# A change to a kernel

A Trainium2 kernel in Tile. Each change is traced through the code before it is run; then its result is given, and at the end why.

## The inputs

From the reference program:

~~~python
D_MODEL = 1024
BATCH = 1
SEQ = 512
DEPTH = 2
GRID_W = 64
CTX_LEN = 256
Q_BLOCK = 128
ROPE_BASE = 10000.0
EPS = 1e-6
A_HEADS = 4
A_HD = 64
A_VD = 2 * A_HD
B_HEADS = 8
B_NOPE = 64
B_ROPE = 32
B_QK = B_NOPE + B_ROPE
B_VD = 64
B_QLORA = 384
B_KVLORA = 256
POOL_WINDOWS = (2, 4, 8, 16)
POOL_GROUP = 128
C_WIDTH = len(POOL_WINDOWS) * POOL_GROUP
D_WIDTH = 512
N_BRANCH = 4
BRANCH_W = 512
D_FF = 4 * D_MODEL
IN_SIZES = (2 * A_HEADS * A_HD, 2 * A_HEADS * A_HD, A_HEADS * A_VD,
            B_QLORA, B_KVLORA, B_ROPE,
            C_WIDTH,
            D_WIDTH, D_WIDTH, D_WIDTH,
            N_BRANCH * D_MODEL)
D_IN = sum(IN_SIZES)
kernel_name = 'hybrid_parallel_gated_diffusion_block'
_drawn_inputs = setup_inputs
def setup_inputs(seed: int = 0) -> dict:
    key = jax.random.key(seed)
    ks = jax.random.split(key, 26)
    f32 = jnp.float32
    def nrm(k, shape, scale):
        return jax.random.normal(k, shape, f32) * scale
    def gain(k, shape, noise=0.05):
        return 1.0 + nrm(k, shape, noise)
    return {
        'x': nrm(ks[0], (BATCH, SEQ, D_MODEL), 1.0),
        'c': nrm(ks[1], (BATCH, D_MODEL), 1.0),
        'ctx': nrm(ks[2], (BATCH, CTX_LEN, D_MODEL), 1.0),
        'c_ctx': nrm(ks[3], (D_MODEL,), 1.0),
        'w_mod': nrm(ks[4], (DEPTH, D_MODEL, 6 * D_MODEL), D_MODEL ** -0.5),
        'b_mod': nrm(ks[5], (DEPTH, 6 * D_MODEL), 0.02),
        'g_norm1': gain(ks[6], (DEPTH, D_MODEL)),
        'g_norm2': gain(ks[7], (DEPTH, D_MODEL)),
        'w_in': nrm(ks[8], (DEPTH, D_MODEL, D_IN), D_MODEL ** -0.5),
        'gq_a': gain(ks[9], (DEPTH, A_HD)),
        'gk_a': gain(ks[10], (DEPTH, A_HD)),
        'lam_a': nrm(ks[11], (DEPTH, 4, A_HD), 0.1),
        'g_sub_a': gain(ks[12], (DEPTH, A_VD)),
        'g_cq': gain(ks[13], (DEPTH, B_QLORA)),
        'w_uq': nrm(ks[14], (DEPTH, B_QLORA, B_HEADS * B_QK), B_QLORA ** -0.5),
        'g_ckv': gain(ks[15], (DEPTH, B_KVLORA)),
        'w_ukv': nrm(ks[16], (DEPTH, B_KVLORA, B_HEADS * (B_NOPE + B_VD)), B_KVLORA ** -0.5),
        'gq_b': gain(ks[17], (DEPTH, B_QK)),
        'gk_b': gain(ks[18], (DEPTH, B_QK)),
        'w_pool': nrm(ks[19], (DEPTH, len(POOL_WINDOWS), POOL_GROUP, POOL_GROUP), POOL_GROUP ** -0.5),
        's_pool': gain(ks[20], (DEPTH, C_WIDTH), 0.1),
        'w_conv': nrm(ks[21], (DEPTH, 3, D_WIDTH), 3 ** -0.5),
        'w_branch': nrm(ks[22], (DEPTH, N_BRANCH, BRANCH_W, D_MODEL), BRANCH_W ** -0.5),
        'w_o': nrm(ks[23], (DEPTH, D_MODEL, D_MODEL), D_MODEL ** -0.5),
        'w_ff1': nrm(ks[24], (DEPTH, D_MODEL, D_FF), D_MODEL ** -0.5),
        'w_ff2': nrm(ks[25], (DEPTH, D_FF, D_MODEL), D_FF ** -0.5),
    }
def setup_inputs(seed=0):
    import zlib
    import numpy as np
    out = dict(_drawn_inputs(seed))
    spreads = {}
    factors = {'gq_a': 8.0,
     'gk_a': 8.0,
     'lam_a': 3.855,
     'g_sub_a': 4.611,
     'g_cq': 8.0,
     'g_ckv': 8.0,
     'gq_b': 8.0,
     'gk_b': 8.0}
    for name, (base, spread) in spreads.items():
        noise = np.random.default_rng([zlib.crc32(name.encode()), seed]).standard_normal(out[name].shape)
        drawn = base * np.exp(spread * noise) if base else spread * noise
        out[name] = jnp.asarray(drawn.astype(out[name].dtype))
    for name, factor in factors.items():
        out[name] = (out[name] * factor).astype(out[name].dtype)
    return out
~~~

## The kernel

This version passes the check below. Parts that the changes do not touch are left out, as marked.

~~~python
import math
from contextlib import ExitStack
import concourse.bass as bass
import concourse.tile as tile
from concourse import mybir
from concourse.masks import make_identity
from concourse._compat import with_exitstack
F32 = mybir.dt.float32
F32R = mybir.dt.float32r
I32 = mybir.dt.int32
AF = mybir.ActivationFunctionType
ALU = mybir.AluOpType
AX = mybir.AxisListType
DEPTH = 2
CT = 256
T = 768
# ... lines 17 to 29 stand in the diff
    hpool = pool("h", 16)
    gpool = pool("g", 24)
    xpool = pool("x", 8)
    wrp = pool("wr", 2)
    wpl = pool("w", 6)
# ... lines 35 to 41 stand in the diff
    psp = pool("psp", 1, space=bass.MemoryType.PSUM)
    ptp = pool("ptp", 2, space=bass.MemoryType.PSUM)
    uid = [0]
    def nm(s):
        uid[0] += 1
        return f"{s}_{uid[0]}"
    def g_tile(shape=(128, T), n="g"):
        return gpool.tile(list(shape), F32R, tag="g", name=nm(n))
    def tmp(shape=(128, 800), n="tmp"):
        return tpool.tile(list(shape), F32, tag="tmp", name=nm(n))
# ... lines 52 to 65 stand in the diff
        else:
            hi = wpl.tile([128, n], F32R, tag="w", name=nm("wh"))
            lo = wpl.tile([128, n], F32R, tag="w", name=nm("wl"))
        S.activation(hi, raw, AF.Copy)
        V.tensor_tensor(out=lo, in0=raw, in1=hi, op=ALU.subtract)
        return hi, lo
    def split_to(hi, lo, src):
# ... lines 73 to 79 stand in the diff
        V.tensor_scalar(y.bitcast(I32), v.bitcast(I32), -0.5, 1597463007.0, op0=ALU.mult, op1=ALU.add)
        for _ in range(3):
            V.tensor_tensor(out=t, in0=y, in1=y, op=ALU.mult)
            V.scalar_tensor_tensor(out=h, in0=t, scalar=-0.5, in1=v, op0=ALU.mult, op1=ALU.mult)
            V.scalar_tensor_tensor(out=y, in0=h, scalar=1.5, in1=y, op0=ALU.add, op1=ALU.mult)
        return y
# ... lines 86 to 107 stand in the diff
        V.tensor_scalar(thv, thv, 0.5, 0.5, op0=ALU.mult, op1=ALU.add)
        V.tensor_tensor(out=silu, in0=silu, in1=thv, op=ALU.mult)
    def mod_bias(l, ch, nv):
        m = mods[l][:, 8 * ch:8 * ch + 8, 0:nv]
        V.tensor_tensor(out=m, in0=m, in1=col(l, C_BM + 8 * ch, 8).unsqueeze(2).to_broadcast([128, 8, nv]), op=ALU.add)
# ... lines 113 to 124 stand in the diff
            PE.transpose(pt[:, 2 * j:2 * j + 2], row[0:2, j * 128:(j + 1) * 128], ident[0:2, 0:2])
        V.tensor_tensor(out=mods[l][:, 8 * ch:8 * ch + 8, :], in0=pt.rearrange("p (a b) -> p a b", b=2),
                        in1=col(l, C_BM + 8 * ch, 8).unsqueeze(2).to_broadcast([128, 8, 2]), op=ALU.add)
    def mod_chunk(l, ch):
        nv = 2 if l < DEPTH - 1 or ch < 2 else 1
# ... lines 130 to 142 stand in the diff
                for j in range(4):
                    PE.transpose(pt[:, j * 128:(j + 1) * 128], acc[v][:, (4 * h + j) * 128:(4 * h + j + 1) * 128], ident)
# ... lines 145 to 153 stand in the diff
            for i, (w, a) in enumerate(((wh, ah), (wh, al), (wl, ah))):
                for c0, c1, _ in segs(full):
                    PE.matmul(ps[:, CT + c0:CT + c1], lhsT=w[:, kt, col0:col0 + 128], rhs=a[:, c0:c1],
                              start=(kt == 0 and i == 0), stop=(kt == n - 1 and i == 2))
    def acc_square(x_t, ss, first, full):
        c0 = 0 if full else CT
# ... lines 160 to 165 left out
    def modnorm(l, x_t, ss, c_g, m0, full):
        t0 = 0 if full else 2
# ... lines 168 to 181 left out
        V.tensor_tensor(out=dg[:, t0:6, :], in0=ident.unsqueeze(1).to_broadcast([128, n, 128]),
                        in1=r.unsqueeze(2).to_broadcast([128, n, 128]), op=ALU.mult)
        R = mm()
        for c0, c1, _ in segs(full):
            PE.matmul(R[:, CT + c0:CT + c1], lhsT=ones, rhs=dg[:, c0 // 128:c1 // 128, :].rearrange("p a b -> p (a b)"),
                      start=True, stop=True)
        res = []
        for d in range(8):
# ... lines 190 to 195 left out
            for c0, c1, v in segs(full):
                sh = mods[l][:, 8 * m0 + d, v:v + 1]
                S.activation(hi[:, c0:c1], t[:, c0:c1], AF.Identity, bias=sh)
                V.scalar_tensor_tensor(out=lo[:, c0:c1], in0=t[:, c0:c1], scalar=sh, in1=hi[:, c0:c1].bitcast(F32),
                                       op0=ALU.add, op1=ALU.subtract)
            res.append((hi, lo))
# ... lines 202 to 212 stand in the diff
            def bc(o, n):
                return rw[:, r0 + o:r0 + o + n].unsqueeze(1).to_broadcast([128, 6, n])
            V.tensor_tensor(out=TA[:, 2 * i], in0=ra[:, 0], in1=bc(0, 64), op=ALU.mult)
            V.tensor_tensor(out=TA[:, 2 * i + 1, :, 0:32], in0=ra[:, 1, :, 0:32], in1=bc(32, 32), op=ALU.mult)
            V.tensor_tensor(out=TA[:, 2 * i + 1, :, 32:64], in0=ra[:, 1, :, 32:64], in1=bc(0, 32), op=ALU.mult)
        for i, r0 in enumerate((R_GQB + 64, R_GKB + 64)):
            def bc(o, n):
                return rw[:, r0 + o:r0 + o + n].unsqueeze(1).to_broadcast([128, 6, n])
            V.tensor_tensor(out=TB[:, 2 * i], in0=rb[:, 0], in1=bc(0, 32), op=ALU.mult)
            V.tensor_tensor(out=TB[:, 2 * i + 1, :, 0:16], in0=rb[:, 1, :, 0:16], in1=bc(16, 16), op=ALU.mult)
            V.tensor_tensor(out=TB[:, 2 * i + 1, :, 16:32], in0=rb[:, 1, :, 16:32], in1=bc(0, 16), op=ALU.mult)
        V.tensor_tensor(out=gno, in0=rw[:, R_GQB:R_GQB + 64], in1=rw[:, R_GKB:R_GKB + 64], op=ALU.mult)
        sm = st()
        for i in range(2):
            a = R_LAM + 128 * i
            V.tensor_tensor(out=rw[:, a:a + 64], in0=rw[:, a:a + 64], in1=rw[:, a + 64:a + 128], op=ALU.mult)
            V.tensor_reduce(sm[:, i:i + 1], rw[:, a:a + 64], axis=AX.X, op=ALU.add)
        S.activation(sm[:, 2:4], sm[:, 0:2], AF.Exp)
        li = 0.8 - 0.6 * math.exp(-0.3 * l)
        V.tensor_scalar(neglam, sm[:, 3:4], sm[:, 2:3], -li, op0=ALU.subtract, op1=ALU.add)
    def tokmm(ps, off, n, h, w, tt, passes_w):
        nk = len(h)
        sl = slice(tt * 128, tt * 128 + 128)
        for kt in range(nk):
# ... lines 237 to 251 left out
        res = [(g_tile(n="qkh"), g_tile(n="qkl")) for _ in range(2)]
# ... lines 253 to 285 left out
    def a_v(l, h1, hp):
        w = chunk_w(l, 4 + hp)
        res = [[None, None], [None, None]]
        for hf, tl in enumerate(halves(False)):
# ... lines 290 to 292 left out
            for hd in range(2):
                v = g_tile((128, 3, 2, 128), "va")
                src = ps[:, :768].rearrange("p (n c) -> p n c", c=256)[:, :, hd * 128:(hd + 1) * 128]
# ... lines 296 to 298 left out
    def scores(qh, ql, kh, kl, pr, t, nk):
        ps = psp.tile([128, 1024], F32, tag="s", name=nm("sc"))
# ... lines 301 to 309 stand in the diff
        S.activation(e[:, :nk], ps[:, :nk], AF.Exp, bias=s_[:, i:i + 1], accum_out=s_[:, i + 2:i + 3])
        return e
    def a_attn(l, q, k, v, head, ydr):
        t0 = 2 if l == DEPTH - 1 else 0
        ob = xt_tile(F32, (128, 6, 128), "ob")
        ms = st(16)
        r1 = st(16)
        for t in range(t0, 6):
            nk = CT if t < 2 else T
# ... lines 319 to 325 stand in the diff
            V.tensor_scalar(s_[:, 5:6], s_[:, 2:3], s_[:, 4:5], neglam, op0=ALU.mult, op1=ALU.mult)
            V.scalar_tensor_tensor(out=es[0][:, :nk], in0=es[1][:, :nk], scalar=s_[:, 5:6], in1=es[0][:, :nk],
# ... lines 328 to 331 left out
            for b0 in range(0, nt, 3):
                bn = min(3, nt - b0)
                pt = pst(bn * 128)
# ... lines 335 to 338 left out
            po = pst(256)
            for kt in range(nt):
                rhs = v[kt // 3][:, kt % 3].rearrange("p a b -> p (a b)")
                PE.matmul(po, lhsT=ph[:, kt, :], rhs=rhs, start=(kt == 0), stop=False)
# ... lines 343 to 350 stand in the diff
        r = rsqrt(ms[:, t0:6], n, 1.0 / 128)
# ... lines 352 to 365 stand in the diff
            return x[:, t0:t0 + n, a:b].unsqueeze(2).to_broadcast([128, n, g, b - a])
        V.tensor_tensor(out=rbuf[:, :, :, 0:16], in0=u[:, :, :, 16:32], in1=tb(GS, 0, 16), op=ALU.mult)
        V.tensor_tensor(out=rbuf[:, :, :, 16:32], in0=u[:, :, :, 0:16], in1=tb(GS, 16, 32), op=ALU.mult)
        V.tensor_tensor(out=u, in0=u, in1=tb(GC, 0, 32), op=ALU.mult)
        V.tensor_tensor(out=dst, in0=u, in1=rbuf, op=ALU.add)
# ... lines 371 to 377 left out
        cq = [(g_tile(n="cqh"), g_tile(n="cql")) for _ in range(3)]
# ... lines 379 to 403 left out
        ckv = [(g_tile(n="ckvh"), g_tile(n="ckvl")) for _ in range(2)]
# ... lines 405 to 429 left out
    def b_q(l, cq, g):
# ... lines 431 to 436 left out
        res = [(g_tile(n="bqh"), g_tile(n="bql")) for _ in range(4)]
        for p in range(1 if last else 0, 3):
# ... lines 439 to 451 left out
            def rb(a, n):
# ... lines 453 to 456 left out
            rope_b_apply(qn[:, :, :, 64:96], rr[:, 0], 2, 4, 0, 2 * p, rr[:, 1])
            for h2 in range(2):
# ... lines 459 to 470 stand in the diff
            return hi[:, kt * 256:(kt + 1) * 256], lo[:, kt * 256:(kt + 1) * 256]
        res = [(g_tile(n="bkh"), g_tile(n="bkl")) for _ in range(2)]
        vt = [g_tile((128, 6, 2, 64), "bv") for _ in range(2)]
        for hf, tl in enumerate(halves(False)):
            ps = mm()
            for j, tt in enumerate(tl):
                tokmm(ps, j * 256, 256, ckv, w, tt, None)
            p3 = ps[:, :768].rearrange("p (a f) -> p a f", f=128)
            sq = tmp((128, 6, 64))
            S.activation(sq, p3[:, :, 0:64], AF.Square)
            ss = st(16)
            V.tensor_reduce(ss[:, 0:6], sq, axis=AX.X, op=ALU.add)
            r = rsqrt(ss, 6, 1.0 / 64)
            kn = tmp((128, 6, 96))
            V.tensor_tensor(out=kn[:, :, 0:64], in0=p3[:, :, 0:64], in1=r.unsqueeze(2).to_broadcast([128, 6, 64]), op=ALU.mult)
            V.tensor_tensor(out=kn[:, :, 0:64], in0=kn[:, :, 0:64], in1=gno.unsqueeze(1).to_broadcast([128, 6, 64]), op=ALU.mult)
            S.activation(kn[:, :, 64:96].rearrange("p (n h) f -> p n h f", h=2),
                         krope[:, 3 * hf:3 * hf + 3, :].unsqueeze(2).to_broadcast([128, 3, 2, 32]), AF.Copy)
            for hd in range(2):
                v4 = p3.rearrange("p (n h) f -> p n h f", h=2)[:, :, hd, 64:128]
                vv = vt[hd][:, 3 * hf:3 * hf + 3]
                split_to(vv[:, :, 0, :], vv[:, :, 1, :], v4)
            for hd in range(2):
                pt = pst(384)
                for j in range(3):
                    PE.transpose(pt[:96, j * 128:(j + 1) * 128], kn[:, 2 * j + hd, :], ident)
                split_to(res[hd][0][:96, hf * 384:(hf + 1) * 384], res[hd][1][:96, hf * 384:(hf + 1) * 384], pt[:96, :])
# ... lines 498 to 504 stand in the diff
            nt = nk // 128
            nb = (nt + 2) // 3
            ph = [xt_tile(F32R, (128, 3, 256), "ph") for _ in range(nb)]
# ... lines 508 to 514 stand in the diff
                for b in range(nb):
                    bn = min(3, nt - 3 * b)
                    pt = pst(bn * 128)
# ... lines 518 to 521 left out
            po = pst(256)
            for kt in range(nt):
                for i, b in enumerate((ph, pl)):
                    PE.matmul(po, lhsT=v[:, kt].rearrange("p a b -> p (a b)"), rhs=b[kt // 3][:, kt % 3, :],
# ... lines 526 to 533 stand in the diff
    def pad_segs(full, a, b):
        return ([(0, CT, a)] if full else []) + [(CT, T, b)]
    def pool_branch(l, h1, g, ydr):
        full = l < DEPTH - 1
        wh, wl = dunit(l, g)
        ps = mm()
        dense(ps, wh, wl, 0, h1, full)
# ... lines 541 to 551 stand in the diff
        while w < 2 ** (g + 1):
# ... lines 553 to 564 left out
            ers = (784 - sh,)
# ... lines 566 to 573 stand in the diff
            split_to(dh[:, c0:c1], dl[:, c0:c1], sv)
        ps2 = mm()
        hi, lo = wload(wpool[l, :, g * 128:(g + 1) * 128], 128)
        dense(ps2, hi.unsqueeze(1), lo.unsqueeze(1), 0, [(dh, dl)], full)
# ... lines 578 to 584 stand in the diff
        wh, wl = dunit(l, 12 + i)
        ps = mm()
# ... lines 587 to 589 left out
        wh, wl = dunit(l, 8 + i)
        ps = mm()
# ... lines 592 to 600 stand in the diff
        y = tmp()
# ... lines 602 to 604 left out
        V.scalar_tensor_tensor(out=y[:, lo_:769], in0=u[:, lo_ + 1:770], scalar=wc(1), in1=y[:, lo_:769], op0=ALU.mult, op1=ALU.add)
        V.scalar_tensor_tensor(out=y[:, lo_:769], in0=u[:, lo_ + 2:771], scalar=wc(2), in1=y[:, lo_:769], op0=ALU.mult, op1=ALU.add)
        wh, wl = dunit(l, 4 + i)
        ps = mm()
# ... lines 609 to 615 stand in the diff
        wh, wl = dunit(l, 16 + 8 * n + d)
        ps = mm()
        dense(ps, wh, wl, 0, h1, full)
        gt = pdp.tile([128, T], F32, tag="pd", name=nm("gt"))
# ... lines 620 to 638 stand in the diff
        c0 = 0 if full else CT
# ... lines 640 to 652 stand in the diff
        early = [(n, d) for n in order for d in range(8)][:NG[l]]
        fill = [lambda i=i: conv_branch(l, h1, i, ydr) for i in range(4)]
        fill += [lambda g=g: pool_branch(l, h1, g, ydr) for g in range(4)]
        fill += [lambda n=n, d=d: gate_unit(l, h1, n, d, gdr) for n, d in early]
# ... lines 657 to 666 stand in the diff
            k = a_qk(l, h1, hp, 1)
            v = a_v(l, h1, hp)
# ... lines 669 to 694 stand in the diff
            ys = []
            for k in range(4):
# ... lines 697 to 707 stand in the diff
                ys.append((yh, yl))
            for dp in range(4):
# ... lines 710 to 712 left out
                for dd in range(2):
# ... lines 714 to 720 stand in the diff
                    dense(ps, wbh, wbl, dd * 128, ys, full)
                    if ni == 0:
                        acc[d] = xt_tile(n="acc")
# ... lines 724 to 729 left out
                    if ni == 3:
                        mh = g_tile(n="mh")
# ... lines 732 to 737 stand in the diff
        ss = pdp.tile([128, T], F32, tag="pd", name=nm("ss"))
        for d in range(8):
            hi, lo = wload(wo[l, d], 1024)
# ... lines 741 to 747 stand in the diff
            acc_square(x_t, ss, d == 0, full)
            x_cur.append(x_t)
        h2 = modnorm(l, x_cur, ss, C_G2, 3, full)
        acts = {}
        def ff1(f):
            hi, lo = wload(wff1[l, f], 1024)
# ... lines 754 to 758 left out
            ah = g_tile(n="ah")
# ... lines 760 to 765 stand in the diff
            ps = mm()
            dense(ps, hi.rearrange("p (k c) -> p k c", c=128), lo.rearrange("p (k c) -> p k c", c=128), 0,
                  [acts[8 * c + k] for k in range(8)], full)
# ... lines 769 to 779 stand in the diff
            if c < 3:
                for f in range(2):
# ... lines 782 to 792 stand in the diff
        return np.asarray(i[k], dtype=np.float32)
# ... lines 794 to 820 left out
        row = np.repeat(np.arange(8, dtype=np.float32), 64)
# ... lines 822 to 839 left out
def build(nc, shapes):
# ... lines 841 to 847 stand in the diff
    import concourse.bacc as _bacc
# ... lines 849 to 855 left out
~~~

## The check

Each version is built for the chip and then run in the instruction-level simulator with its race detector on. The run must end, and the outputs must be finite and agree with the reference within bounds. A version can fail by a data race, a semaphore race, a deadlock, NaN or inf, wrong values, a read of memory that it has not written, or a refusal by the build. The simulator fills memory that was never written with NaN and refuses most reads of bytes that still belong to an earlier tile. Tile gives a tile its slot at its first write; tiles of one tag take their slots in the order in which the code first writes them, while other ready work may be reordered; a deadlock over slots is found when the kernel is built.

## Change 1, to the kernel above

~~~diff
--- before.py
+++ after.py
@@ -17,13 +17,270 @@
 EPS = 1e-6
 C_BM, C_G1, C_G2, C_SP, C_WC, C_GCQ, C_GCKV, C_GS, NCOL = 0, 48, 56, 64, 68, 80, 83, 85, 86
 R_GQA, R_GKA, R_GQB, R_GKB, R_LAM, NROW = 0, 64, 128, 224, 320, 576
+LEAD = ({'A': (0.0, 0.95)},) * 2
 NG = (32, 32)
 FS = ((1, 1, 4, 4, 4, 4, 4, 4, 4, 4, 4, 4, 4, 4, 4),) * 2
+class _Rec:
+    def __init__(self, plan, eng, real):
+        self.plan, self.eng, self.real = plan, eng, real
+    def __getattr__(self, meth):
+        def f(*a, **k):
+            self.plan.rec(self.eng, getattr(self.real, meth), meth, a, k)
+        return f
+class Plan:
+    ENG = ('PE', 'ACT', 'DVE', 'POOL', 'SP')
+    def __init__(self):
+        self.ops = []
+        self.keys = []
+        self.phase_ops = {}
+        self.base = 0.0
+        self.stream = 'B'
+    def rec(self, eng, fn, meth, a, k):
+        i = len(self.ops)
+        ap0 = k['out'] if 'out' in k else a[0]
+        outs = [ap0] + ([k['accum_out']] if k.get('accum_out') is not None else [])
+        ins = [x for x in a[(0 if 'out' in k else 1):] if isinstance(x, bass.AP)]
+        ins += [v for n, v in k.items() if n not in ('out', 'accum_out') and isinstance(v, bass.AP)]
+        cost = self.cost(eng, meth, outs[0], ins, k)
+        self.ops.append([eng, fn, a, k, cost, outs, ins])
+        self.keys.append(0.0)
+        self.phase_ops.setdefault(self.stream, []).append(i)
+    def flush(self, span=None, lead=None):
+        tot = {s: sum(self.ops[i][4] for i in o if self.ops[i][0] == 'PE') for s, o in self.phase_ops.items()}
+        all_ = sum(tot.values())
+        for s, o in self.phase_ops.items():
+            t = 0.0
+            f = all_ / max(tot[s], 1.0)
+            off, sc = (lead or {}).get(s, (0.0, 1.0))
+            for i in o:
+                self.keys[i] = self.base + off * all_ + sc * t * f
+                if self.ops[i][0] == 'PE':
+                    t += self.ops[i][4]
+        self.base += all_
+        self.phase_ops = {}
+        self.stream = 'B'
+    @staticmethod
+    def free(ap):
+        n = 1
+        for _, c in ap.ap[1:]:
+            n *= c
+        return n
+    def cost(self, eng, meth, out, ins, k):
+        n = self.free(out)
+        if eng == 'PE':
+            if meth == 'transpose':
+                return 109.0 if n > 64 else 60.0
+            if ins[0].dtype == F32R:
+                return n / 2.4 + 3 if n >= 256 else 4 * n / 2.4
+            return max(853.0, 4 * n / 2.4)
+        if eng == 'ACT':
+            psum = any(x.space == bass.MemoryType.PSUM for x in ins[:1])
+            c = 0.833 * n + (52 if psum else 94)
+            c += 93.0 * (len(ins) - 1) + (93.0 if k.get('accum_out') is not None else 0)
+            return c
+        if eng == 'DVE':
+            psum = any(x.space == bass.MemoryType.PSUM for x in ins) or out.space == bass.MemoryType.PSUM
+            if meth == 'tensor_reduce':
+                return 1.04 * self.free(ins[0]) + 69
+            if meth == 'reciprocal':
+                return 6.4 * n + 69
+            if meth == 'tensor_tensor':
+                return 1.04 * n + 69
+            if meth == 'scalar_tensor_tensor':
+                return 1.04 * n + 69 + 60 * (len(ins) - 2)
+            return (1.04 if psum else 0.52) * n + 69 + 60 * (len(ins) - 1)
+        if eng == 'POOL':
+            return 1.0 * n + 80
+        return 500.0
+    @staticmethod
+    def region(ap):
+        t = ap.tensor
+        dims = list(ap.ap)
+        if ap.space == bass.MemoryType.DRAM:
+            hi = ap.offset + sum((c - 1) * s for s, c in dims) + 1
+            return 0, 1, ap.offset, hi
+        pitch = 1
+        for d in t.shape[1:]:
+            pitch *= d
+        p0, f0 = divmod(ap.offset, pitch)
+        f1 = f0 + sum((c - 1) * s for s, c in dims[1:]) + 1
+        if ap.space == bass.MemoryType.PSUM:
+            f0, f1 = f0 // 512 * 512, (f1 + 511) // 512 * 512
+        return p0, p0 + dims[0][1], f0, f1
+    def order(self):
+        import heapq
+        ops, n = self.ops, len(self.ops)
+        preds = [set() for _ in range(n)]
+        acc = {}
+        tiles = {}
+        for i, (eng, fn, a, k, cost, outs, ins) in enumerate(ops):
+            touched = set()
+            for w, aps in ((0, ins), (1, outs)):
+                for ap in aps:
+                    t = ap.tensor
+                    if not hasattr(t, 'tag'):
+                        continue
+                    nm_ = t.name
+                    r = self.region(ap)
+                    ws, rs = acc.setdefault(nm_, ([], []))
+                    for (q0, q1, g0, g1, j) in ws:
+                        if q0 < r[1] and r[0] < q1 and g0 < r[3] and r[2] < g1 and j != i:
+                            preds[i].add(j)
+                    if w:
+                        for (q0, q1, g0, g1, j) in rs:
+                            if q0 < r[1] and r[0] < q1 and g0 < r[3] and r[2] < g1 and j != i:
+                                preds[i].add(j)
+                    if nm_ not in touched:
+                        touched.add(nm_)
+                        if nm_ not in tiles:
+                            dram = ap.space == bass.MemoryType.DRAM
+                            tiles[nm_] = [None if dram else t.tag, t.tag_meta.bufs if not dram else 0, i, 0]
+                        tiles[nm_][3] += 1
+                        if tiles[nm_][2] != i:
+                            preds[i].add(tiles[nm_][2])
+            for ap in ins:
+                if hasattr(ap.tensor, 'tag'):
+                    acc[ap.tensor.name][1].append((*self.region(ap), i))
+            for ap in outs:
+                if hasattr(ap.tensor, 'tag'):
+                    ws, rs = acc[ap.tensor.name]
+                    r = self.region(ap)
+                    if eng == 'PE':
+                        ws[:] = [x for x in ws if not (x[:4] == r)]
+                    ws.append((*r, i))
+        succ = [[] for _ in range(n)]
+        for i in range(n):
+            for j in preds[i]:
+                succ[j].append(i)
+        npred = [len(p) for p in preds]
+        tagq, tagfree, first = {}, {}, {}
+        optiles = [[] for _ in range(n)]
+        for nm_, (tag, bufs, f, c) in tiles.items():
+            if tag is None:
+                continue
+            if tag not in tagq:
+                tagq[tag] = []
+                tagfree[tag] = [0.0] * bufs
+            tagq[tag].append((f, nm_))
+            first.setdefault(f, []).append(nm_)
+        self.alloc = {i: [tiles[x][0] for x in v] for i, v in first.items()}
+        for tag in tagq:
+            tagq[tag].sort()
+            tagq[tag].reverse()
+        for i, (eng, fn, a, k, cost, outs, ins) in enumerate(ops):
+            s = set(ap.tensor.name for ap in outs + ins if hasattr(ap.tensor, 'tag'))
+            optiles[i] = [x for x in s if tiles[x][0] is not None]
+        left = {nm_: v[3] for nm_, v in tiles.items()}
+        lastuse = {}
+        ready_t = [0.0] * n
+        E = {e: j for j, e in enumerate(self.ENG)}
+        fut = [[] for _ in self.ENG]
+        rdy = [[] for _ in self.ENG]
+        tf = [0.0] * len(self.ENG)
+        dma_free = 0.0
+        res = []
+        def try_slots(i):
+            while first.get(i):
+                nm_ = first[i][-1]
+                tag = tiles[nm_][0]
+                q = tagq[tag]
+                if q[-1][1] != nm_ or not tagfree[tag]:
+                    return False
+                t = heapq.heappop(tagfree[tag])
+                ready_t[i] = max(ready_t[i], t)
+                q.pop()
+                first[i].pop()
+                if q and tagfree[tag]:
+                    wake.append(q[-1][0])
+            return True
+        wake = []
+        depok = [False] * n
+        def enqueue(i):
+            depok[i] = True
+            if try_slots(i):
+                heapq.heappush(fut[E[ops[i][0]]], (ready_t[i], i))
+        def drain():
+            while wake:
+                j = wake.pop()
+                if depok[j] and first.get(j):
+                    if try_slots(j):
+                        heapq.heappush(fut[E[ops[j][0]]], (ready_t[j], j))
+        for i in range(n):
+            if npred[i] == 0:
+                enqueue(i)
+        drain()
+        done = 0
+        while done < n:
+            best, be = None, -1
+            for e in range(len(self.ENG)):
+                if rdy[e]:
+                    c = tf[e]
+                elif fut[e]:
+                    c = max(tf[e], fut[e][0][0])
+                else:
+                    continue
+                if best is None or c < best:
+                    best, be = c, e
+            if be < 0:
+                stuck = [(t, q[-1]) for t, q in tagq.items() if q and not tagfree[t]]
+                raise RuntimeError(f'planner stuck at {done}/{n}: {stuck[:8]}')
+            while fut[be] and fut[be][0][0] <= best:
+                _, i = heapq.heappop(fut[be])
+                heapq.heappush(rdy[be], (self.keys[i], i))
+            _, i = heapq.heappop(rdy[be])
+            eng, cost = ops[i][0], ops[i][4]
+            start = best
+            tf[be] = start + cost
+            fin = start + cost
+            if eng == 'SP':
+                b = 4 * self.free(ops[i][5][0]) * ops[i][5][0].ap[0][1]
+                dma_free = max(dma_free, fin + 650) + b / 360.0
+                fin = dma_free + 900
+            res.append((start, i))
+            done += 1
+            for j in succ[i]:
+                je = ops[j][0]
+                if je == eng:
+                    lat = {'PE': 0.0, 'SP': 0.0}.get(eng, 60.0)
+                else:
+                    lat = 0.0 if eng == 'SP' else (360.0 if je == 'PE' else 180.0)
+                if fin + lat > ready_t[j]:
+                    ready_t[j] = fin + lat
+                npred[j] -= 1
+                if npred[j] == 0:
+                    enqueue(j)
+            for nm_ in optiles[i]:
+                lastuse[nm_] = max(lastuse.get(nm_, 0.0), fin)
+                left[nm_] -= 1
+                if left[nm_] == 0:
+                    tag = tiles[nm_][0]
+                    heapq.heappush(tagfree[tag], lastuse[nm_] + 150.0)
+                    if tagq[tag]:
+                        wake.append(tagq[tag][-1][0])
+            drain()
+        self.model_time = max(tf)
+        return res
+    def replay(self, tc):
+        res = sorted(self.order())
+        prev = {}
+        info = mybir.DependencyInfo(mybir.DependencyClass.NoSync, mybir.DependencyReason.DATA)
+        for _, i in res:
+            eng, fn, a, k = self.ops[i][:4]
+            ins = fn(*a, **k).ins
+            if eng in prev:
+                tc.add_manual_dep(ins, prev[eng][1], info, reason="engine order")
+            prev[eng] = (eng, ins.name)
+            for tag in self.alloc.get(i, ()):
+                if tag in prev and prev[tag][0] != eng:
+                    tc.add_manual_dep(ins, prev[tag][1], info, reason="slot order")
+                prev[tag] = (eng, ins.name)
 @with_exitstack
 def tile_block(ctx, tc, xT, ccol, wmod, cols, rows, wqkv, wcq, wckv, wuq, wukv, wpool,
                wdense, wbr, wo, wff1, wff2, rope_a, rope_b, edges, out):
     nc = tc.nc
-    V, S, PE = nc.vector, nc.scalar, nc.tensor
+    plan = Plan()
+    V, S, PE = _Rec(plan, 'DVE', nc.vector), _Rec(plan, 'ACT', nc.scalar), _Rec(plan, 'PE', nc.tensor)
+    G, SP = _Rec(plan, 'POOL', nc.gpsimd), _Rec(plan, 'SP', nc.sync)
     def pool(name, bufs=1, **kw):
         return ctx.enter_context(tc.tile_pool(name=name, bufs=bufs, **kw))
     cpool = pool("const")
@@ -35,7 +292,7 @@
     epool = pool("e", 3)
     tpool = pool("tmp", 4)
     pdp = pool("pd", 3)
-    stp = pool("st", 16)
+    stp = pool("st", 12)
     nwp = pool("nw", 2)
     dpool = pool("d", 1, space=bass.MemoryType.DRAM)
     pmm = pool("pmm", 2, space=bass.MemoryType.PSUM)
@@ -52,14 +309,16 @@
     def xt_tile(dt=F32, shape=(128, T), n="xx"):
         return xpool.tile(list(shape), dt, tag="x", name=nm(n))
     def st(n=16):
-        return stp.tile([128, n], F32, tag="st", name=nm("st"))
+        return stp.tile([128, n], F32, tag="st" + plan.stream, name=nm("st"))
     def mm():
         return pmm.tile([128, 1024], F32, tag="mm", name=nm("mm"))
     def pst(cols_):
+        if plan.stream == 'B':
+            return mm()[:, 0:cols_]
         return ptp.tile([128, cols_], F32, tag="pt", name=nm("pst"))
     def wload(src, n, in_g=False):
         raw = wrp.tile([128, n], F32, tag="wr", name=nm("wr"))
-        nc.sync.dma_start(raw, src)
+        SP.dma_start(raw, src)
         if in_g:
             hi = g_tile((128, n), "wgh")
             lo = g_tile((128, n), "wgl")
@@ -73,7 +332,7 @@
         S.activation(hi, src, AF.Copy)
         V.tensor_tensor(out=lo, in0=src, in1=hi, op=ALU.subtract)
     def rsqrt(ss, n, scale):
-        nw = nwp.tile([128, 4, 32], F32, tag="nw", name=nm("nw"))
+        nw = nwp.tile([128, 4, 16], F32, tag="nw" + plan.stream, name=nm("nw"))
         v, y, t, h = (nw[:, i, :n] for i in range(4))
         for a, b, s_ in ([(0, n, scale)] if isinstance(scale, float) else scale):
             V.tensor_scalar(nw[:, 0, a:b], ss[:, a:b], s_, EPS, op0=ALU.mult, op1=ALU.add)
@@ -86,22 +345,22 @@
     ident = cpool.tile([128, 128], F32, name="ident")
     make_identity(nc, ident)
     ones = cpool.tile([128, 128], F32, name="ones")
-    nc.gpsimd.memset(ones, 1.0)
+    G.memset(ones, 1.0)
     ctile = cpool.tile([128, DEPTH, NCOL], F32, name="ctile")
-    nc.sync.dma_start(ctile, cols)
+    SP.dma_start(ctile, cols)
     TA = cpool.tile([128, 4, 6, 64], F32, name="TA")
     TB = cpool.tile([128, 4, 6, 32], F32, name="TB")
     gno = cpool.tile([128, 64], F32, name="gno")
     neglam = cpool.tile([128, 1], F32, name="neglam")
     krope = cpool.tile([128, 6, 32], F32, name="krope")
     edge = cpool.tile([128, 4, 2, 8], F32, name="edge")
-    nc.sync.dma_start(edge, edges)
+    SP.dma_start(edge, edges)
     mods = [cpool.tile([128, 48, 2], F32, name=f"mod{l}") for l in range(DEPTH)]
     def col(l, c, n=1):
         return ctile[:, l, c:c + n]
     silu = cpool.tile([128, 8, 2], F32, name="silu")
     def make_silu():
-        nc.sync.dma_start(silu, ccol)
+        SP.dma_start(silu, ccol)
         th = st(16)
         thv = th.rearrange("p (a b) -> p a b", b=2)
         S.activation(thv, silu, AF.Tanh, scale=0.5)
@@ -113,12 +372,12 @@
     def mod_chunk_pe(l, ch):
         ps = mm()
         for kt in range(8):
-            raw = wrp.tile([128, 1024], F32, tag="wr", name=nm("wm"))
-            nc.sync.dma_start(raw, wmod[l, kt * 128:(kt + 1) * 128, ch * 1024:(ch + 1) * 1024])
+            raw = wpl.tile([128, 1024], F32, tag="w", name=nm("wm"))
+            SP.dma_start(raw, wmod[l, kt * 128:(kt + 1) * 128, ch * 1024:(ch + 1) * 1024])
             for h in range(2):
                 PE.matmul(ps[0:2, h * 512:(h + 1) * 512], lhsT=silu[:, kt, :], rhs=raw[:, h * 512:(h + 1) * 512],
                           start=(kt == 0), stop=(kt == 7))
-        row = wpl.tile([128, 1024], F32, tag="w", name=nm("mrow"))
+        row = wrp.tile([128, 1024], F32, tag="wr", name=nm("mrow"))
         S.activation(row[0:2, :], ps[0:2, :], AF.Copy)
         pt = pst(16)
         for j in range(8):
@@ -130,13 +389,15 @@
         acc = [wpl.tile([128, 1024], F32, tag="w", name=nm("macc")) for _ in range(nv)]
         for kt in range(8):
             raw = wrp.tile([128, 1024], F32, tag="wr", name=nm("wm"))
-            nc.sync.dma_start(raw, wmod[l, kt * 128:(kt + 1) * 128, ch * 1024:(ch + 1) * 1024])
+            SP.dma_start(raw, wmod[l, kt * 128:(kt + 1) * 128, ch * 1024:(ch + 1) * 1024])
             for v in range(nv):
                 if kt == 0:
                     V.tensor_scalar(acc[v], raw, silu[:, kt, v:v + 1], None, op0=ALU.mult)
                 else:
                     V.scalar_tensor_tensor(out=acc[v], in0=raw, scalar=silu[:, kt, v:v + 1], in1=acc[v],
                                            op0=ALU.mult, op1=ALU.add)
+            if kt < 7:
+                yield
         for v in range(nv):
             for h in range(2):
                 pt = pst(512)
@@ -145,9 +406,18 @@
                 V.tensor_reduce(mods[l][:, 8 * ch + 4 * h:8 * ch + 4 * h + 4, v],
                                 pt.rearrange("p (a b) -> p a b", b=128), axis=AX.X, op=ALU.add)
         mod_bias(l, ch, nv)
+        yield
+    modq = []
+    def mod_step(n=1):
+        for _ in range(n):
+            while modq:
+                if next(modq[0], 0) == 0:
+                    modq.pop(0)
+                    continue
+                break
     def segs(full):
         return ([(0, CT, 1)] if full else []) + [(CT, T, 0)]
-    def dense(ps, wh, wl, col0, acts, full, wcols=128):
+    def dense(ps, wh, wl, col0, acts, full):
         n = len(acts)
         for kt in range(n):
             ah, al = acts[kt]
@@ -202,11 +472,11 @@
         return res
     def tables(l):
         rw = tmp((128, NROW), "rw")
-        nc.sync.dma_start(rw, rows[l:l + 1, :].partition_broadcast(128))
+        SP.dma_start(rw, rows[l:l + 1, :].partition_broadcast(128))
         ra = tmp((128, 2, 6, 64), "ra")
-        nc.sync.dma_start(ra, rope_a)
+        SP.dma_start(ra, rope_a)
         rb = tmp((128, 2, 6, 32), "rb")
-        nc.sync.dma_start(rb, rope_b)
+        SP.dma_start(rb, rope_b)
         V.tensor_scalar(rw[:, R_GQA:R_GQA + 64], rw[:, R_GQA:R_GQA + 64], 0.125, None, op0=ALU.mult)
         V.tensor_scalar(rw[:, R_GQB:R_GQB + 96], rw[:, R_GQB:R_GQB + 96], float(96 ** -0.5), None, op0=ALU.mult)
         for i, r0 in enumerate((R_GQA, R_GKA)):
@@ -301,9 +571,9 @@
         for i, (a, b) in enumerate(((qh, kh), (qh, kl), (ql, kh))):
             for c0, c1 in ((0, min(nk, 512)), (512, nk)):
                 if c1 > c0:
-                    ins = PE.matmul(ps[:, c0:c1], lhsT=a[pr, t * 128:t * 128 + 128], rhs=b[pr, c0:c1],
-                                    start=(i == 0), stop=(i == 2))
-        return ps, ins.ins
+                    PE.matmul(ps[:, c0:c1], lhsT=a[pr, t * 128:t * 128 + 128], rhs=b[pr, c0:c1],
+                              start=(i == 0), stop=(i == 2))
+        return ps
     def softmax_exp(ps, nk, s_, i):
         V.tensor_reduce(s_[:, i:i + 1], ps[:, :nk], axis=AX.X, op=ALU.max, negate=True)
         e = epool.tile([128, T], F32, tag="e", name=nm("e"))
@@ -319,7 +589,7 @@
             s_ = st(16)
             es = []
             for j in range(2):
-                ps, _ = scores(q[0], q[1], k[0], k[1], slice(64 * j, 64 * j + 64), t, nk)
+                ps = scores(q[0], q[1], k[0], k[1], slice(64 * j, 64 * j + 64), t, nk)
                 es.append(softmax_exp(ps, nk, s_, j))
             V.reciprocal(s_[:, 4:5], s_[:, 3:4])
             V.reciprocal(r1[:, t:t + 1], s_[:, 2:3])
@@ -343,8 +613,7 @@
                 PE.matmul(po, lhsT=pl[:, kt, :], rhs=rhs, start=False, stop=(kt == nt - 1))
             S.activation(ob[:, t, :], po[:, 128:256], AF.Copy)
             V.tensor_tensor(out=ob[:, t, :], in0=po[:, 0:128], in1=ob[:, t, :], op=ALU.add)
-            jk = tmp((128, 128))
-            S.activation(jk, ob[:, t, :], AF.Square, accum_out=ms[:, t:t + 1])
+            S.activation(po[:, 128:256], ob[:, t, :], AF.Square, accum_out=ms[:, t:t + 1])
         n = 6 - t0
         V.tensor_tensor(out=ms[:, t0:6], in0=ms[:, t0:6], in1=r1[:, t0:6], op=ALU.mult)
         V.tensor_tensor(out=ms[:, t0:6], in0=ms[:, t0:6], in1=r1[:, t0:6], op=ALU.mult)
@@ -352,14 +621,14 @@
         V.tensor_tensor(out=r, in0=r, in1=r1[:, t0:6], op=ALU.mult)
         V.tensor_tensor(out=ob[:, t0:6, :], in0=ob[:, t0:6, :], in1=r.unsqueeze(2).to_broadcast([128, n, 128]), op=ALU.mult)
         li = 0.8 - 0.6 * math.exp(-0.3 * l)
-        yt = tmp()
+        yt = xt_tile(n="yt")
         for b0 in range(t0, 6, 3 if t0 == 0 else 2):
             bn = 3 if t0 == 0 else 2
             pt = pst(bn * 128)
             for b in range(bn):
                 PE.transpose(pt[:, b * 128:(b + 1) * 128], ob[:, b0 + b, :], ident)
             V.tensor_scalar(yt[:, b0 * 128:(b0 + bn) * 128], pt, col(l, C_GS), 1.0 - li, op0=ALU.mult, op1=ALU.mult)
-        nc.scalar.dma_start(ydr[0][head][:, t0 * 128:T], yt[:, t0 * 128:T])
+        SP.dma_start(ydr[0][head][:, t0 * 128:T], yt[:, t0 * 128:T])
     def rope_b_apply(dst, u, n, g, tab, t0, rbuf):
         GC, GS = TB[:, 2 * tab], TB[:, 2 * tab + 1]
         def tb(x, a, b):
@@ -459,12 +728,12 @@
                 pt = pst(512)
                 for hh in range(2):
                     for j in range(2):
-                        ins = PE.transpose(pt[:96, hh * 256 + j * 128:hh * 256 + (j + 1) * 128], qn[:, j, 2 * h2 + hh, :], ident)
+                        PE.transpose(pt[:96, hh * 256 + j * 128:hh * 256 + (j + 1) * 128], qn[:, j, 2 * h2 + hh, :], ident)
                 for hh in range(2):
                     q_ = res[2 * h2 + hh]
                     split_to(q_[0][:96, p * 256:(p + 1) * 256], q_[1][:96, p * 256:(p + 1) * 256],
                              pt[:96, hh * 256:(hh + 1) * 256])
-        return res, ins.ins
+        return res
     def b_kv(l, ckv, hp):
         hi, lo = wload(wukv[l, hp // 2, :, (hp % 2) * 512:(hp % 2 + 1) * 512], 512)
         def w(kt):
@@ -498,7 +767,7 @@
         return res, vt
     def b_attn(l, q, k, v, head, ydr):
         t0 = 1 if l == DEPTH - 1 else 0
-        yt = tmp()
+        yt = xt_tile(n="yt")
         hs = slice((head % 2) * 64, (head % 2) * 64 + 64)
         for pr in range(t0, 3):
             nk = CT if pr == 0 else T
@@ -508,7 +777,7 @@
             pl = [xt_tile(F32R, (128, 3, 256), "pl") for _ in range(nb)]
             for j in range(2):
                 s_ = st(16)
-                ps, gate = scores(q[0], q[1], k[0], k[1], slice(0, 96), 2 * pr + j, nk)
+                ps = scores(q[0], q[1], k[0], k[1], slice(0, 96), 2 * pr + j, nk)
                 e = softmax_exp(ps, nk, s_, 0)
                 V.reciprocal(s_[:, 4:5], s_[:, 2:3])
                 V.tensor_scalar(e[:, :nk], e[:, :nk], s_[:, 4:5], None, op0=ALU.mult)
@@ -526,8 +795,7 @@
                               start=(kt == 0 and i == 0), stop=(kt == nt - 1 and i == 1))
             S.activation(yt[:, pr * 256:(pr + 1) * 256], po, AF.Copy)
         for i in range(2):
-            nc.scalar.dma_start(ydr[1][head // 2][i, hs, t0 * 256:T], yt[64 * i:64 * i + 64, t0 * 256:T])
-        return gate
+            SP.dma_start(ydr[1][head // 2][i, hs, t0 * 256:T], yt[64 * i:64 * i + 64, t0 * 256:T])
     def dunit(l, ct):
         hi, lo = wload(wdense[l, ct], 1024)
         return hi.rearrange("p (k c) -> p k c", c=128), lo.rearrange("p (k c) -> p k c", c=128)
@@ -541,11 +809,11 @@
         s_ = pdp.tile([128, 800], F32, tag="pd", name=nm("pool"))
         lo_ = 0 if full else 272
         if full:
-            nc.gpsimd.memset(s_[:, 0:8], 0.0)
-            nc.gpsimd.memset(s_[:, 264:280], 0.0)
+            G.memset(s_[:, 0:8], 0.0)
+            G.memset(s_[:, 264:280], 0.0)
         else:
-            nc.gpsimd.memset(s_[:, 272:280], 0.0)
-        nc.gpsimd.memset(s_[:, 792:800], 0.0)
+            G.memset(s_[:, 272:280], 0.0)
+        G.memset(s_[:, 792:800], 0.0)
         for c0, c1, o in pad_segs(full, 8, 280):
             S.activation(s_[:, o:o + c1 - c0], ps[:, CT + c0:CT + c1], AF.Copy)
         w, end = 1, 800
@@ -566,8 +834,8 @@
         for e0 in ers:
             eR = s_[:, e0:e0 + 8]
             V.tensor_tensor(out=eR, in0=eR, in1=edge[:, g, 1, :], op=ALU.mult)
-        dh = xt_tile(F32R, n="dh")
-        dl = xt_tile(F32R, n="dl")
+        dh = wpl.tile([128, T], F32R, tag="w", name=nm("dh"))
+        dl = wpl.tile([128, T], F32R, tag="w", name=nm("dl"))
         for c0, c1, o in pad_segs(full, 8 - sh, 280 - sh):
             sv = s_[:, o:o + c1 - c0]
             V.scalar_tensor_tensor(out=sv, in0=sv, scalar=1.0 / w, in1=ps[:, CT + c0:CT + c1], op0=ALU.mult, op1=ALU.subtract)
@@ -578,7 +846,7 @@
         c0 = 0 if full else CT
         y = tmp()
         S.activation(y[:, c0:T], ps2[:, CT + c0:1024], AF.Copy, scale=col(l, C_SP + g))
-        nc.scalar.dma_start(ydr[2][g][:, c0:T], y[:, c0:T])
+        SP.dma_start(ydr[2][g][:, c0:T], y[:, c0:T])
     def conv_branch(l, h1, i, ydr):
         full = l < DEPTH - 1
         c0 = 0 if full else CT
@@ -592,9 +860,9 @@
         dense(ps, wh, wl, 0, h1, full)
         u = pdp.tile([128, 800], F32, tag="pd", name=nm("cu"))
         if full:
-            nc.gpsimd.memset(u[:, 0:1], 0.0)
-        nc.gpsimd.memset(u[:, 257:258], 0.0)
-        nc.gpsimd.memset(u[:, 770:771], 0.0)
+            G.memset(u[:, 0:1], 0.0)
+        G.memset(u[:, 257:258], 0.0)
+        G.memset(u[:, 770:771], 0.0)
         for a, b, o in pad_segs(full, 1, 258):
             V.tensor_tensor(out=u[:, o:o + b - a], in0=ps[:, CT + a:CT + b], in1=px[:, a:b], op=ALU.mult)
         lo_ = 0 if full else 257
@@ -609,7 +877,7 @@
         dense(ps, wh, wl, 0, h1, full)
         for a, b, o in pad_segs(full, 0, 257):
             V.tensor_tensor(out=y[:, o:o + b - a], in0=ps[:, CT + a:CT + b], in1=y[:, o:o + b - a], op=ALU.mult)
-            nc.scalar.dma_start(ydr[3][i][:, a:b], y[:, o:o + b - a])
+            SP.dma_start(ydr[3][i][:, a:b], y[:, o:o + b - a])
     def gate_unit(l, h1, n, d, gdr):
         full = l < DEPTH - 1
         c0 = 0 if full else CT
@@ -620,19 +888,18 @@
         S.activation(gt[:, c0:], ps[:, CT + c0:1024], AF.Tanh, scale=0.5)
         if gdr is None:
             return gt
-        nc.scalar.dma_start(gdr[n][d][:, c0:], gt[:, c0:])
-    E = mybir.EngineType
-    ctx.enter_context(tc.manual_schedule(engines={E.SP}))
+        SP.dma_start(gdr[n][d][:, c0:], gt[:, c0:])
     make_silu()
-    for ch in (1, 0):
-        mod_chunk_pe(0, ch)
+    tables(0)
     x_cur = []
     ss = pdp.tile([128, T], F32, tag="pd", name="ss0")
     for d in range(8):
         x_t = xt_tile()
-        nc.sync.dma_start(x_t, xT[d])
+        SP.dma_start(x_t, xT[d])
         acc_square(x_t, ss, d == 0, True)
         x_cur.append(x_t)
+    for ch in (1, 0):
+        mod_chunk_pe(0, ch)
     x_src = [xT[d] for d in range(8)]
     for l in range(DEPTH):
         full = l < DEPTH - 1
@@ -640,13 +907,12 @@
         ydr = [[dpool.tile([2, 128, T] if n == 1 else [128, T], F32, tag=f"y{l}{n}{k}", name=f"y{l}{n}{k}") for k in range(4)]
                for n in range(4)]
         gdr = [[dpool.tile([128, T], F32, tag=f"g{l}{n}{k}", name=f"g{l}{n}{k}") for k in range(8)] for n in range(4)]
-        tables(l)
         h1 = modnorm(l, x_cur, ss, C_G1, 0, True)
         if l > 0:
             x_src = []
             for d in range(8):
                 dt_ = dpool.tile([128, T], F32, tag=f"xs{l}{d}", name=f"xs{l}{d}")
-                nc.scalar.dma_start(dt_[:, c0:T], x_cur[d][:, c0:T])
+                SP.dma_start(dt_[:, c0:T], x_cur[d][:, c0:T])
                 x_src.append(dt_)
         x_cur = []
         order = (1, 0, 2, 3)
@@ -657,10 +923,12 @@
         nfill = len(fill)
         slots = FS[l]
         def do_fill(i):
-            with tc.high_priority(offset=-20000):
-                while fill and (nfill - len(fill)) < nfill * sum(slots[:i + 1]) / sum(slots):
-                    fill.pop(0)()
-        step = 0
+            while fill and (nfill - len(fill)) < nfill * sum(slots[:i + 1]) / sum(slots):
+                fill.pop(0)()
+                mod_step()
+        if full:
+            modq.extend([mod_chunk(l, ch) for ch in range(2, 6)])
+        plan.flush()
         qkv = []
         for hp in range(2):
             q = a_qk(l, h1, hp, 0)
@@ -669,26 +937,24 @@
             qkv += [(q[0], k[0], v[0]), (q[1], k[1], v[1])]
             do_fill(hp)
         for h in range(4):
+            plan.stream = 'A'
             a_attn(l, *qkv[h], h, ydr)
+            plan.stream = 'B'
             do_fill(2 + h)
-            if l == 0:
-                mod_chunk(0, 2 + h)
         cq, ckv = b_latent(l, h1)
         do_fill(6)
         for g in range(2):
-            if g == 0:
-                q, gate = b_q(l, cq, g)
-            else:
-                with tc.issue_after(gate):
-                    q, gate = b_q(l, cq, g)
+            q = b_q(l, cq, g)
             for i in range(2):
-                with tc.issue_after(gate):
-                    k, v = b_kv(l, ckv, 2 * g + i)
+                k, v = b_kv(l, ckv, 2 * g + i)
                 do_fill(7 + 4 * g + 2 * i)
+                plan.stream = 'A'
                 for hd in range(2):
-                    gate = b_attn(l, q[2 * i + hd], k[hd], v[hd], 4 * g + 2 * i + hd, ydr)
+                    b_attn(l, q[2 * i + hd], k[hd], v[hd], 4 * g + 2 * i + hd, ydr)
+                plan.stream = 'B'
                 do_fill(8 + 4 * g + 2 * i)
         do_fill(99)
+        plan.flush(lead=LEAD[l])
         acc = [None] * 8
         mrg = [None] * 8
         for ni, n in enumerate(order):
@@ -697,11 +963,11 @@
                 yr = tmp()
                 if n == 1:
                     y2 = tmp()
-                    nc.sync.dma_start(yr[:, c0:T], ydr[n][k][0, :, c0:T])
-                    nc.sync.dma_start(y2[:, c0:T], ydr[n][k][1, :, c0:T])
+                    SP.dma_start(yr[:, c0:T], ydr[n][k][0, :, c0:T])
+                    SP.dma_start(y2[:, c0:T], ydr[n][k][1, :, c0:T])
                     V.tensor_tensor(out=yr[:, c0:T], in0=yr[:, c0:T], in1=y2[:, c0:T], op=ALU.add)
                 else:
-                    nc.sync.dma_start(yr[:, c0:T], ydr[n][k][:, c0:T])
+                    SP.dma_start(yr[:, c0:T], ydr[n][k][:, c0:T])
                 yh = g_tile(n="yh")
                 yl = g_tile(n="yl")
                 split_to(yh[:, c0:], yl[:, c0:], yr[:, c0:T])
@@ -714,7 +980,7 @@
                     d = 2 * dp + dd
                     if (n, d) in early:
                         gt = pdp.tile([128, T], F32, tag="pd", name=nm("gt"))
-                        nc.sync.dma_start(gt[:, c0:], gdr[n][d][:, c0:])
+                        SP.dma_start(gt[:, c0:], gdr[n][d][:, c0:])
                     else:
                         gt = gate_unit(l, h1, n, d, None)
                     ps = mm()
@@ -732,6 +998,8 @@
                         ml = g_tile(n="ml")
                         split_to(mh[:, c0:], ml[:, c0:], acc[d][:, c0:])
                         mrg[d] = (mh, ml)
+        mod_step(99)
+        plan.flush()
         m2 = st(16)
         nv = 2 if full else 1
         V.tensor_scalar(m2.rearrange("p (a b) -> p a b", b=2)[:, :, 0:nv], mods[l][:, 16:24, 0:nv], 0.5, None, op0=ALU.mult)
@@ -741,7 +1009,7 @@
             ps = mm()
             dense(ps, hi.rearrange("p (k c) -> p k c", c=128), lo.rearrange("p (k c) -> p k c", c=128), 0, mrg, full)
             x_t = xt_tile()
-            nc.sync.dma_start(x_t[:, c0:], x_src[d][:, c0:T])
+            SP.dma_start(x_t[:, c0:], x_src[d][:, c0:T])
             for a, b, v_ in segs(full):
                 V.scalar_tensor_tensor(out=x_t[:, a:b], in0=ps[:, CT + a:CT + b], scalar=m2[:, 2 * d + v_:2 * d + v_ + 1],
                                        in1=x_t[:, a:b], op0=ALU.mult, op1=ALU.add)
@@ -760,6 +1028,7 @@
             al = g_tile(n="al")
             split_to(ah[:, c0:], al[:, c0:], a[:, c0:T])
             acts[f] = (ah, al)
+            mod_step()
         ss = None if not full else pdp.tile([128, T], F32, tag="pd", name=nm("ss"))
         def ff2(c, d):
             hi, lo = wload(wff2[l, c, d], 1024)
@@ -769,11 +1038,15 @@
             for a, b, v_ in segs(full):
                 V.scalar_tensor_tensor(out=x_cur[d][:, a:b], in0=ps[:, CT + a:CT + b], scalar=mods[l][:, 40 + d, v_:v_ + 1],
                                        in1=x_cur[d][:, a:b], op0=ALU.mult, op1=ALU.add)
+            mod_step()
             if c == 3:
                 if full:
                     acc_square(x_cur[d], ss, d == 0, True)
                 else:
-                    nc.scalar.dma_start(out[d], x_cur[d][:, CT:])
+                    SP.dma_start(out[d], x_cur[d][:, CT:])
+        if full:
+            tables(l + 1)
+            modq.extend([mod_chunk(l + 1, ch) for ch in range(6)])
         for f in range(8):
             ff1(f)
         for c in range(4):
@@ -782,11 +1055,11 @@
                     ff1(8 * (c + 1) + f)
             for d in range(8):
                 ff2(c, d)
-                if full and c < 3 and d in (3, 7):
-                    mod_chunk(1, 2 * c + d // 4)
             if c < 3:
                 for f in range(2, 8):
                     ff1(8 * (c + 1) + f)
+        plan.flush()
+    plan.replay(tc)
 def _prep(i):
     import numpy as np
     def A(k):
@@ -841,7 +1114,7 @@
     import concourse.tile as _tile
     args = [nc.dram_tensor(f"in_{k}_dram", list(shapes[k]), F32, kind="ExternalInput").ap() for k in _ORDER]
     o = nc.dram_tensor("out_0_dram", [8, 128, 512], F32, kind="ExternalOutput").ap()
-    with _tile.TileContext(nc) as tc:
+    with _tile.TileContext(nc, schedule_with_timeline_sim=True) as tc:
         tile_block(tc, *args, o)
 def kernel(**inputs):
     import numpy as _np
~~~

### Trace

1. Hunks, in order.
- New `LEAD`, `_Rec`, `Plan`: engine calls are recorded, list-scheduled against a model of dependencies and slots, then emitted by `replay` with manual edges. `V, S, PE, G, SP` become recorders.
- `stp` goes from 16 to 12 bufs, and its tag splits into `stA`/`stB`.
- `pst` in stream B returns `mm()[:, 0:cols_]` (tag "mm", 2 bufs of 2 banks).
- `nw` becomes [128,4,16] with tags `nwA`/`nwB`.
- memsets and loads go through `G`/`SP`; every `nc.scalar.dma_start` moves to SP.
- `mod_chunk_pe`: `raw` moves to tag "w", `row` to tag "wr".
- `mod_chunk` becomes a generator, driven by `modq`/`mod_step`.
- `scores`, `b_q`, `b_attn` lose their gate returns.
- `a_attn`: the Square dump goes to `po[:, 128:256]`; `yt` moves to tag "x", as in `b_attn`.
- `pool_branch`: `dh`, `dl` move to tag "w".
- `manual_schedule`, `high_priority` and `issue_after` are removed; `tables` and the mod chunks move; `flush` and `replay` are added.
- `TileContext` gets `schedule_with_timeline_sim=True`.

2. Emission order. Tile derives its waits from the emitted order, so `res` must respect every data edge. `order` adds read-after-write and write-after-write edges from `ws`, and write-after-read edges from `rs`. It also adds an edge to each tile's first toucher. A successor starts at or after `fin + lat`, and every cost is positive, so `sorted` by start is topological. Semaphores remain Tile's, including the PSUM bank tracking. No new race source appears here.

3. Does `region` miss an overlap? SBUF ranges are bounding intervals, which over-cover. `bitcast(I32)` keeps the 4-byte element and so the offsets. PSUM is rounded to 512 columns, so any two accesses to a bank are ordered. The PE pruning `ws[:] = [x for x in ws if not (x[:4] == r)]` drops an older write only after `preds[i].add(j)` has chained the new one to it, so accumulation order (`start` first) survives. Tensors without `tag` are the external inputs, which are read only, and `out`, where each `out[d]` is written once. `ident` is written by `make_identity(nc, ident)` directly, before `replay`.

4. Manual edges. "engine order" links each instruction to the previous emitted one on its engine. "slot order" links a first writer to the previous first writer of the tag. Both point backwards in emission order, given the argument order as written. The planner models FIFO allocation per tag, with release after the last use. If its list completes, emission order is itself an executable sequence. The deciding matter is therefore whether `planner stuck` is raised, which depends on program-order slot use.

5. Tag "mm" with `pst` in stream B (2 slots).
- `mod_chunk_pe`: `ps` is last read by `S.activation(row[0:2, :], ps[0:2, :], ...)`, and `pt` takes the other slot.
- `b_kv`, hf=0: `ps` takes slot 0, `pt` for hd=0 takes slot 1. `pt` for hd=1 needs either one. The readers of `ps` (Square, the `kn` multiply, the v `split_to`) need no later "mm" tile. For hf=1 the pattern repeats.
- `pool_branch`: `ps` stays live until the subtract into `sv`, and `ps2` is the only later tile.
- `a_qk`, `b_latent` and most of `b_q` are left out, so their live counts cannot be formed.
- The largest printed `pst` is 512 columns, within 1024. `po` is only taken in stream A, on "pt".

6. Tag "w" (6 slots). In `mod_chunk_pe`, eight `raw` tiles rotate, each freed by its two matmuls. A suspended generator holds `acc`, with nv = 2 for layer 0 and for layer 1 chunks 0 and 1.
- `pool_branch` with `acc` open: `wh`, `wl` (2), `dh`, `dl` (2), then `hi`, `lo` (2) make 8 requests.
- `wh`/`wl` die after the first `dense`. `dh`/`dl` are first written only after `ps` is complete. So the peak is acc 2 + dh, dl + hi, lo = 6, which equals the pool.
- `conv_branch`, `gate_unit` and the ff units hold one pair at a time beside `acc`.
- Stream A takes no "w" tile in the printed lines.
The count fits with no slot to spare.

7. Generator counts. Each chunk yields 7 times inside the loop and once at the end, 8 in all. On exhaustion `next(..., 0) == 0` pops and continues, and a yielded `None` compares unequal to 0.
- Layer 0: 40 fills give 40 steps. Chunks 2 to 5 need 32, and `mod_step(99)` precedes `m2`'s read of `mods[l][:, 16:24]`.
- FF phase: 32 `ff1` + 32 `ff2` = 64 steps for 6 × 8 = 48. All of `mods[1]` is recorded before `modnorm(1, ...)`.
- At l=1, `full` is false and nothing is queued.
- Chunks 1 and 0 of layer 0 are recorded before the first `modnorm`.

8. Tag "x" (8 slots).
- In attention `x_cur` has been released; at l=1 this follows the spill DMAs.
- `b_attn`, pr=0: `yt` is first written at the end of the trip, after `ph`, `pl` with nb = 1. For pr=1 and 2, nb = (6+2)//3 = 2, so 4 + `yt` = 5.
- `a_attn` holds `ob`, `yt` and the left-out `ph`/`pl`. `dh`/`dl` have left this tag, which lowers pressure.
- `yt` is 768 wide and the writes end at T = 768.

9. Moved `tables`. `tables(0)` holds `rw`, `ra`, `rb` in 3 of 4 "tmp" slots and frees them unaided. `tables(1)` is recorded after all of layer 0's attention, so the write-after-read edges on `TA`, `TB`, `gno` and `neglam` hold it behind the last readers. `krope` is not touched by it.

10. The Square into PSUM. `po[:, 128:256]` is read by the ACT Copy, then `po[:, 0:128]` by the DVE add. Square reads `ob[:, t, :]`, which that add writes, so the ACT write to the bank follows the DVE read. The write is fp32, a 4-byte type, as the Trainium skill's "PSUM — Partial Sum Buffer" requires of ScalarE. The next user of the slot begins with `start=(kt == 0)` or a transpose.

11. `nw` width and "st".
- The printed `rsqrt` calls use n of at most 6. Calls in `a_qk`, `b_latent` and `b_q` are left out; an n above 16 there would break the slice.
- `stA` per head holds `ms`, `r1` and a rotating `s_`, in 12 slots.
- Space: st goes from 16 × 64 = 1024 to 24 × 64 = 1536 bytes per partition; nw stays 2 × 512 = 4 × 256. PSUM stays 4 + 2 + 2 = 8 banks.

12. Stores on SP. A store that waits for compute could block a load queued behind it. Its producers come earlier in emission order and never depend on a later SP entry, so this costs time only. The DRAM tiles `ydr`, `gdr` and `xs` carry `tag`, so the planner orders their reloads after the stores.

13. Weighing. No printed line gives a certain fault. The open risks are build-time ones: a planner stall or slice overflow in left-out code, attribute use such as `tag_meta`, and Tile's slot release disagreeing with the plan. The riskiest new access is `hi, lo = wload(wpool[...], 128)` beside an open `acc` pair. It closes because `dh`/`dl` are first written in `split_to(dh[:, c0:c1], ...)`, after `wh`/`wl` are spent. The forecast is a pass, with a build refusal or slot deadlock as the next most likely outcomes.

Verdict before the run: it passes the check (chance of passing: 62 in 100).

### Result

The version passed the check.

## Why change 1 passed

A near version deadlocked:

~~~text
DeadlockException: Deadlock detected!
Tile cu_334_497 (needed by I-4023, InstMemset from kernel.py::267) is waiting for a slot of tag 'pd' of pool 'pd' (bufs=3); all of that tag's slots are held by cu_151_314, cu_237_400, cu_318_481.
Tile wm_39_154 (needed by I-4140, InstDMACopy from kernel.py::267) is waiting for a slot of tag 'w' of pool 'w' (bufs=6); all of that tag's slots are held by wm_33_148, wm_34_149, wm_35_150, wm_36_151, wm_37_152, wm_38_153.
If the tiles on a line above must be live at the same time, raise bufs= for their tag or give some of them another tag.
  line 1123, in kernel: build(nc, {k: v.shape for k, v in d.items()})
[cut]
~~~

From that version to this one:

~~~diff
--- before.py
+++ after.py
@@ -137,4 +137,6 @@
                             tiles[nm_] = [None if dram else t.tag, t.tag_meta.bufs if not dram else 0, i, 0]
                         tiles[nm_][3] += 1
+                        if tiles[nm_][2] != i:
+                            preds[i].add(tiles[nm_][2])
             for ap in ins:
                 if hasattr(ap.tensor, 'tag'):
~~~

The most fragile place is the planner's slot model. `try_slots` takes a slot for a tile's first toucher alone. Another instruction on a disjoint part of that tile has no data edge to it.

In `conv_branch`, `u[:, 0:1]`, `u[:, 257:258]` and `u[:, 770:771]` are three disjoint memsets with no inputs. Without `preds[i].add(tiles[nm_][2])`, the second and third have `npred == 0`, are ready at time 0 and are emitted near the start. Tile gives a slot at the first write, so each `cu` tile claims "pd" early.

The message fits. With bufs=3, three `cu` tiles hold every slot, and `cu_334_497`, the fourth of `range(4)`, waits at memset I-4023. Likely the "engine order" and "slot order" chains then block the remaining work; the message does not print the cycle. The `wm_39_154` line is likely downstream: six `raw` tiles wait for matmuls that cannot run.

With the added edge, every access follows the tile's planned first write, so Tile's allocation matches the plan. In the earlier kernel these memsets were emitted in program order, after the `dense` calls before them. The rule comes from the check's slot rule and the code. The pass settles nothing about the chip (not run).

The trace in hindsight. The forecast was right. Step 2 noted the deciding line, "an edge to each tile's first toucher", but only as one more edge. No step tested it against the disjoint memsets on `u` or `s_`, and tag "pd" was never counted. Step 13 ranked the "w" count of 6 as riskiest, while the near version's first reported wait is on "pd". One clause of step 3 is false: the rounding to 512 columns does not order any two accesses to a bank, since `order` gives no overlap edge to two reads or to accesses on disjoint partitions; keeping two engines apart on a bank stays with Tile, as step 2 says. Steps 5, 8 and 11 rested on left-out lines, and step 4 on the unseen argument order of `add_manual_dep`. The pass settles these doubts: no planner stall, no `nw` overflow, `tag_meta` accepted, and slot release compatible with the plan.

To carry over. When a change reorders emission with its own slot model, check that every access to a pooled tile is held behind the write at which the model allocates it. Writes to disjoint ranges, above all input-free ones such as padding memsets, are the ones that data edges miss.
